# A change to a kernel

A Trainium2 kernel in Tile. Each change is traced through the code before it is run; then its result is given, and at the end why.

## The inputs

From the reference program:

~~~python
D_MODEL = 1024
BATCH = 1
SEQ = 256
DEPTH = 1
D_RNN = 1024
RNN_BLOCKS = 16
RNN_BW = D_RNN // RNN_BLOCKS
CONV_W = 4
LRU_C = 8.0
N_HEADS = 16
N_KV = 4
HEAD_DIM = 64
GROUP = N_HEADS // N_KV
WINDOW = 128
BLOCK_Q = 128
Q_DIM = N_HEADS * HEAD_DIM
KV_DIM = N_KV * HEAD_DIM
N_EXPERTS = 32
TOP_K = 4
D_FF = 1024
SWIGLU_LIMIT = 7.0
SWIGLU_ALPHA = 1.702
MOE_BLOCK = 128
EPS = 1e-6
SPLITS = (D_RNN, D_RNN, Q_DIM, KV_DIM, KV_DIM, D_MODEL, D_MODEL)
D_IN = sum(SPLITS)
kernel_name = "hybrid_rglru_swa_sink_moe_block"
_drawn_inputs = setup_inputs
def setup_inputs(seed: int = 0) -> dict:
    key = jax.random.key(seed)
    ks = jax.random.split(key, 24)
    f32 = jnp.float32
    L = DEPTH
    def nrm(k, shape, scale):
        return jax.random.normal(k, shape, f32) * scale
    def gain(k, shape):
        return 1.0 + 0.05 * jax.random.normal(k, shape, f32)
    u = jax.random.uniform(ks[12], (L, D_RNN), f32, 0.9, 0.999)
    sig = u ** (1.0 / LRU_C)
    rg_lambda = jnp.log(sig) - jnp.log1p(-sig)
    return {
        "x": nrm(ks[0], (BATCH, SEQ, D_MODEL), 1.0),
        "c": nrm(ks[1], (BATCH, D_MODEL), 1.0),
        "w_ada": nrm(ks[2], (L, D_MODEL, 6 * D_MODEL), 0.5 * D_MODEL ** -0.5),
        "b_ada": nrm(ks[3], (L, 6 * D_MODEL), 0.02),
        "norm_pre_mix": gain(ks[4], (L, D_MODEL)),
        "norm_post_mix": gain(ks[5], (L, D_MODEL)),
        "norm_pre_ffn": gain(ks[6], (L, D_MODEL)),
        "norm_post_ffn": gain(ks[7], (L, D_MODEL)),
        "w_in": nrm(ks[8], (L, D_MODEL, D_IN), D_MODEL ** -0.5),
        "b_in": nrm(ks[9], (L, D_IN), 0.02),
        "conv_w": nrm(ks[10], (L, CONV_W, D_RNN), CONV_W ** -0.5),
        "conv_b": nrm(ks[11], (L, D_RNN), 0.02),
        "rg_w_a": nrm(ks[13], (L, RNN_BLOCKS, RNN_BW, RNN_BW), RNN_BW ** -0.5),
        "rg_b_a": nrm(ks[14], (L, D_RNN), 0.02),
        "rg_w_x": nrm(ks[15], (L, RNN_BLOCKS, RNN_BW, RNN_BW), RNN_BW ** -0.5),
        "rg_b_x": nrm(ks[16], (L, D_RNN), 0.02),
        "rg_lambda": rg_lambda,
        "attn_sinks": nrm(ks[17], (L, N_HEADS), 0.5),
        "w_o_rnn": nrm(ks[18], (L, D_RNN, D_MODEL), D_RNN ** -0.5),
        "w_o_attn": nrm(ks[19], (L, Q_DIM, D_MODEL), Q_DIM ** -0.5),
        "w_out": nrm(ks[20], (L, D_MODEL, D_MODEL), D_MODEL ** -0.5),
        "router_w": nrm(ks[21], (L, D_MODEL, N_EXPERTS), D_MODEL ** -0.5),
        "router_b": nrm(ks[22], (L, N_EXPERTS), 0.01),
        "moe_w1": nrm(jax.random.fold_in(ks[23], 0), (L, N_EXPERTS, D_MODEL, 2 * D_FF), D_MODEL ** -0.5),
        "moe_b1": nrm(jax.random.fold_in(ks[23], 1), (L, N_EXPERTS, 2 * D_FF), 0.02),
        "moe_w2": nrm(jax.random.fold_in(ks[23], 2), (L, N_EXPERTS, D_FF, D_MODEL), D_FF ** -0.5),
        "moe_b2": nrm(jax.random.fold_in(ks[23], 3), (L, N_EXPERTS, D_MODEL), 0.02),
    }
def setup_inputs(seed=0):
    import zlib
    import numpy as np
    out = dict(_drawn_inputs(seed))
    spreads = {}
    factors = {'norm_post_ffn': 4.123,
     'rg_b_a': 8.0,
     'rg_b_x': 8.0,
     'attn_sinks': 4.331,
     'router_b': 3.359,
     'moe_b1': 8.0,
     'moe_b2': 8.0}
    for name, (base, spread) in spreads.items():
        noise = np.random.default_rng([zlib.crc32(name.encode()), seed]).standard_normal(out[name].shape)
        drawn = base * np.exp(spread * noise) if base else spread * noise
        out[name] = __import__('jax').numpy.asarray(drawn.astype(out[name].dtype))
    for name, factor in factors.items():
        out[name] = (out[name] * factor).astype(out[name].dtype)
    return out
~~~

## The kernel

This version passes the check below. Parts that the changes do not touch are left out, as marked.

~~~python
import math
from contextlib import ExitStack
import concourse.bass as bass
import concourse.tile as tile
from concourse import mybir
from concourse._compat import with_exitstack
F32 = mybir.dt.float32
I32 = mybir.dt.int32
AF = mybir.ActivationFunctionType
OP = mybir.AluOpType
AX = mybir.AxisListType
ENG = mybir.EngineType
P = 128
D = 1024
S = 256
KC = D // P
NH = 16
E = 32
CAP = 64
NR = S // CAP
# ... lines 21 to 23 left out
RING = 14
NEG = -1.0e30
BIG = 3.0e38
VEC = {}
_o = 0
for _n, _w in (("b_ada", 48), ("n_pre_mix", 8), ("n_post_mix", 8), ("n_pre_ffn", 8), ("n_post_ffn", 8),
               ("b_xr", 8), ("b_gr", 8), ("b_q", 8), ("b_k", 2), ("b_ga_r", 8), ("b_ga_a", 8),
               ("cw0", 8), ("cw1", 8), ("cw2", 8), ("cw3", 8), ("cb", 8), ("rba", 8), ("rbx", 8), ("lam", 8)):
    VEC[_n] = (_o, _w)
    _o += _w
NVEC = _o
# ... lines 35 to 41 stand in the diff
    big = ctx.enter_context(tc.tile_pool(name="big", bufs=1))
    ring = ctx.enter_context(tc.tile_pool(name="ring", bufs=RING))
    tmp = ctx.enter_context(tc.tile_pool(name="tmp", bufs=12))
    sm = ctx.enter_context(tc.tile_pool(name="sm", bufs=2))
    def wtile(src, shape):
        t = ring.tile([P] + list(shape), F32, name="w", tag="w")
        nc.sync.dma_start(out=t, in_=src)
# ... lines 49 to 92 stand in the diff
    ada = consts.tile([P, 48], F32, name="ada")
    def ada_tile(i, js):
        wt = wtile(w_ada[i], (2, D))
# ... lines 96 to 167 stand in the diff
    nc.vector.tensor_scalar(lt[:, 1], lt[:, 0], 2.0, None, op0=OP.add)
    nc.vector.reciprocal(lt[:, 1], lt[:, 1])
    nc.vector.tensor_tensor(lt[:, 0], lt[:, 0], lt[:, 1], op=OP.mult)
    nc.vector.tensor_tensor(lt[:, 1], lt[:, 0], lt[:, 0], op=OP.mult)
    nc.vector.tensor_scalar(lt[:, 2], lt[:, 1], 1.0 / 17, 1.0 / 15, op0=OP.mult, op1=OP.add)
    for n in (13, 11, 9, 7, 5, 3, 1):
        nc.vector.tensor_tensor(lt[:, 2], lt[:, 2], lt[:, 1], op=OP.mult)
        nc.vector.tensor_scalar(lt[:, 2], lt[:, 2], 1.0 / n, None, op0=OP.add)
    nc.vector.scalar_tensor_tensor(lt[:, 2], lt[:, 2], 2.0, lt[:, 0], op0=OP.mult, op1=OP.mult)
    nc.vector.tensor_scalar(lt[:, 3], v("lam"), -1.0, 0.0, op0=OP.mult, op1=OP.max)
# ... lines 178 to 224 stand in the diff
        for blk, gs in ((0, (0, 1, 2, 3)), (1, (0, 1)), (1, (2, 3))):
            n = P * (blk + 1)
            nd = nd0 if blk == 0 else nd1
            bb = [bank((len(gs), n)) for _ in range(2)]
            for i, g in enumerate(gs):
# ... lines 230 to 236 stand in the diff
                nc.vector.tensor_reduce(mx[:, blk, half * 4 + gs[0]:half * 4 + gs[0] + len(gs)], t, axis=AX.X,
                                        op=OP.max)
                tiles[blk, half, gs[0]] = t
        skp = sink[:, pr * 8:pr * 8 + 8]
        nm = sm.tile([P, 2, 8], F32, name="nm")
        es = sm.tile([P, 2, 8], F32, name="es")
        den = sm.tile([P, 2, 8], F32, name="den")
        nc.vector.tensor_tensor(mx, mx, skp[:, None, :].to_broadcast([P, 2, 8]), op=OP.max)
        nc.vector.tensor_scalar(nm, mx, -1.0, None, op0=OP.mult)
        nc.vector.tensor_tensor(es, nm, skp[:, None, :].to_broadcast([P, 2, 8]), op=OP.add)
        nc.scalar.activation(es, es, AF.Exp)
        for (blk, half, g0), t in tiles.items():
            for i in range(t.shape[1]):
                h = half * 4 + g0 + i
                nc.scalar.activation(t[:, i], t[:, i], AF.Exp, bias=nm[:, blk, h:h + 1],
                                     accum_out=den[:, blk, h:h + 1])
        nc.vector.tensor_tensor(den, den, es, op=OP.add)
        nc.vector.reciprocal(den, den)
        for (blk, half, g0), t in tiles.items():
            ng, n = t.shape[1], t.shape[2]
            h = half * 4 + g0
            nc.gpsimd.tensor_tensor(t, t, den[:, blk, h:h + ng, None].to_broadcast([P, ng, n]), op=OP.mult)
        return tiles
    def apply(pr, tiles):
        for blk in range(2):
            o = bank((4, P))
            for kb in range(blk + 1):
                for half in range(2):
                    b = bank((4, P))
                    for g in range(4):
                        t = tiles[blk, half, 0 if blk == 0 else g // 2 * 2]
                        gi = g if blk == 0 else g % 2
                        nc.tensor.transpose(b[:, g], t[:, gi, kb * P:(kb + 1) * P], ident)
                    pT = t2((4, P))
                    if half == 0:
                        nc.scalar.activation(pT, b, AF.Copy)
                    else:
                        nc.vector.tensor_copy(pT, b)
                    kv = pr * 2 + half
# ... lines 276 to 412 stand in the diff
        pms = []
        for t in range(2):
            pm = t2((4, CAP), name="pm")
# ... lines 416 to 422 stand in the diff
                f = 2 * i + n
                for t in range(2):
                    nc.tensor.matmul(ps[:, n], ht[:, t, f * P:(f + 1) * P], pms[t].rearrange("p a b -> p (a b)"),
                                     start=t == 0, stop=t == 1)
            nc.scalar.activation(xg[:, 2 * i:2 * i + 2].rearrange("p f e s -> p f (e s)"), ps, AF.Copy)
        return xg
    def gather1(e, r):
        xg = t2((KC, CAP), name="xg1")
        ps = psum.tile([P, KC, CAP], F32, name="cb", tag="cb", bufs=2)
        pms = []
        for t in range(2):
            pm = t2((CAP,), name="pm")
            nc.vector.tensor_scalar(pm, iota[:, r * CAP:(r + 1) * CAP], pos[:, t, e:e + 1], None, op0=OP.is_equal)
# ... lines 436 to 441 left out
    def first(e, xk, w1t, aT):
# ... lines 443 to 445 left out
        for o, base in ((g, 0), (l, D)):
# ... lines 447 to 457 left out
        nc.scalar.activation(s, gl, AF.Sigmoid, scale=ALPHA)
# ... lines 459 to 461 left out
        ps = psum.tile([P, 4, P], F32, name="m", tag="m", bufs=1)
# ... lines 463 to 465 left out
    def second(e, r, aT, w2t):
        pg = t2((2, 2, CAP), name="pg")
        for t in range(2):
            nc.vector.tensor_scalar(pg[:, t], iota[:, None, r * CAP:(r + 1) * CAP].to_broadcast([P, 2, CAP]),
                                    pos[:, t, e:e + 1], gate[:, t, e:e + 1], op0=OP.is_equal, op1=OP.mult)
        ps = psum.tile([P, 2, P], F32, name="m", tag="m", bufs=1)
        for t in range(2):
            nc.tensor.transpose(ps[:, t], pg[:, t].rearrange("p a b -> p (a b)"), ident)
        G = t2((S,), name="G")
        nc.scalar.activation(G, ps.rearrange("p a b -> p (a b)"), AF.Copy)
        y = psum.tile([P, 512], F32, name="y", tag="y", bufs=1)
        for k in range(KC):
            lhs = aT[:, k % 4, (k // 4) * 64:(k // 4 + 1) * 64]
            for h in range(2):
                nc.tensor.matmul(y[h * 64:(h + 1) * 64], lhs, w2t[k // 2][:, k % 2, h * 512:(h + 1) * 512],
# ... lines 481 to 495 stand in the diff
        with tc.If(n > r * CAP):
            body(r)
            if r + 1 < NR:
                more(n, r + 1, body)
    xgs = {0: gather4(0)}
    for e in range(E):
        w1t = [wtile(w1[e, k], (2 * D,)) for k in range(KC)]
        w2t = [wtile(w2[e, k], (2, D)) for k in range(4)]
        n = nc.values_load(cnt[:, e:e + 1], engines=engines, min_val=0, max_val=S,
                           skip_runtime_bounds_check_because="a count of the tokens")
        aT = t2((4, P), name="aT")
# ... lines 507 to 513 stand in the diff
        more(n, 1, one)
        if e % 4 == 2 and e + 2 < E:
# ... lines 516 to 531 stand in the diff
    from concourse.bass_utils import run_bass_kernel_spmd
    a = {k: np.asarray(z)[0] if k != "c" else np.asarray(z) for k, z in inputs.items()}
    def cols(z):
        return z.reshape(-1, P).T
    heads = []
    for pr in range(2):
        for g in range(4):
            heads += [8 * pr + g, 8 * pr + 4 + g]
    perm = np.concatenate([np.arange(h * 64, h * 64 + 64) for h in heads])
    w_in, b_in = a["w_in"], a["b_in"]
    cut = np.cumsum([0, D, D, D, 256, 256, D, D])
# ... lines 543 to 545 left out
    def pairs(w):
        n = w.shape[1] // 256
        return w.reshape(KC, P, n, 2, P).transpose(2, 1, 3, 0, 4)
    ada_order = [j for k in range(8) for j in (k, 8 + k)] + list(range(16, 48))
    w_ada = a["w_ada"].T.reshape(48, P, D)[ada_order].reshape(24, 2, P, D).transpose(0, 2, 1, 3)
    vecs = np.concatenate([cols(z) for z in (
        a["b_ada"], a["norm_pre_mix"], a["norm_post_mix"], a["norm_pre_ffn"], a["norm_post_ffn"],
        bi[0], bi[1], bi[2], bi[3], bi[5], bi[6], a["conv_w"][0], a["conv_w"][1], a["conv_w"][2], a["conv_w"][3],
        a["conv_b"], a["rg_b_a"], a["rg_b_x"], a["rg_lambda"])], axis=1)
    rows = np.concatenate([bi[4], a["attn_sinks"], a["router_b"]])[None]
    bd = np.zeros((P, 2, KC, P), np.float32)
    for i, nme in enumerate(("rg_w_a", "rg_w_x")):
        z = a[nme]
        for j in range(16):
            s = (j % 2) * 64
# ... lines 561 to 566 stand in the diff
        "rows": rows,
        "w_ada": w_ada,
        "w_g1": np.concatenate([wi[0], wi[1]], axis=1).reshape(KC, P, 2048),
        "w_qk": np.concatenate([pairs(wi[3]), pairs(wi[2])], axis=0),
        "w_v": wi[4].reshape(KC, P, S).transpose(1, 0, 2),
        "w_gate": np.concatenate([pairs(wi[5]), pairs(wi[6])], axis=0),
# ... lines 573 to 579 stand in the diff
        "w2": a["moe_w2"].reshape(E, 4, 2, P, D).transpose(0, 1, 3, 2, 4),
        "b2": a["moe_b2"],
    }
# ... lines 583 to 591 stand in the diff
~~~

## The check

Each version is built for the chip and then run in the instruction-level simulator with its race detector on. The run must end, and the outputs must be finite and agree with the reference within bounds. A version can fail by a data race, a semaphore race, a deadlock, NaN or inf, wrong values, a read of memory that it has not written, or a refusal by the build. The simulator fills memory that was never written with NaN and refuses most reads of bytes that still belong to an earlier tile. Tile gives a tile its slot at its first write; tiles of one tag take their slots in the order in which the code first writes them, while other ready work may be reordered; a deadlock over slots is found when the kernel is built.

## Change 1, to the kernel above

~~~diff
--- before.py
+++ after.py
@@ -35,7 +35,7 @@
 ROWS = {"v": (0, 256), "sink": (256, 16), "rb": (272, 32)}
 NROW = 304
 @with_exitstack
-def tile_hybrid_block(ctx: ExitStack, tc: tile.TileContext, xT, c, vecs, rows, w_ada, w_g1, w_qk, w_v, w_gate,
+def tile_hybrid_block(ctx: ExitStack, tc: tile.TileContext, x_in, xT, c, vecs, rows, w_ada, w_g1, w_qk, w_v, w_gate,
                       w_bd, w_or, w_oa, w_o, w_router, w1, b1, w2, b2, out):
     nc = tc.nc
     consts = ctx.enter_context(tc.tile_pool(name="consts", bufs=1))
@@ -49,44 +49,27 @@
         return t
     def t2(shape=(512,), parts=P, name="t2"):
         return tmp.tile([parts] + list(shape), F32, name=name, tag="t2")
-    x = big.tile([P, KC, S], F32, name="x", tag="x")
-    nc.sync.dma_start(out=x, in_=xT)
     cb = ring.tile([P, D], F32, name="cb", tag="w")
     nc.scalar.dma_start(out=cb, in_=bass.AP(tensor=c.tensor, offset=c.offset, ap=[[0, P], [1, D]]))
+    x = big.tile([P, 2, D], F32, name="x", tag="x")
+    nc.sync.dma_start(out=x, in_=x_in)
     vec = consts.tile([P, NVEC], F32, name="vec")
     nc.scalar.dma_start(out=vec, in_=vecs)
-    row = consts.tile([P, NROW], F32, name="row")
-    nc.scalar.dma_start(out=row, in_=bass.AP(tensor=rows.tensor, offset=rows.offset, ap=[[0, P], [1, NROW]]))
-    rw = consts.tile([P, KC, E], F32, name="rw")
-    nc.scalar.dma_start(out=rw, in_=w_router)
     def v(name, j=None):
         o, w = VEC[name]
         return vec[:, o:o + w] if j is None else vec[:, o + j:o + j + 1]
-    iota = consts.tile([P, S], F32, name="iota")
-    nc.gpsimd.iota(iota, pattern=[[1, S]], base=0, channel_multiplier=0, allow_small_or_imprecise_dtypes=True)
-    kmq = t2((S,), name="kmq")
-    nc.gpsimd.iota(kmq, pattern=[[1, S]], base=-P, channel_multiplier=-1, allow_small_or_imprecise_dtypes=True)
     nd0 = consts.tile([P, P], F32, name="nd0")
     nc.gpsimd.iota(nd0, pattern=[[1, P]], base=0, channel_multiplier=-1, allow_small_or_imprecise_dtypes=True)
     ident = consts.tile([P, P], F32, name="ident")
     nc.vector.tensor_scalar(ident, nd0, 0.0, None, op0=OP.is_equal)
-    before = consts.tile([P, P], F32, name="before")
-    nc.vector.tensor_scalar(before, nd0, 0.0, None, op0=OP.is_gt)
     ones = consts.tile([P, P], F32, name="ones")
     nc.vector.memset(ones, 1.0)
     eps = consts.tile([P, 1], F32, name="eps")
     nc.vector.memset(eps, EPS)
-    nc.gpsimd.affine_select(out=nd0, in_=nd0, pattern=[[-1, P]], compare_op=OP.is_ge, fill=NEG, base=0,
-                            channel_multiplier=1)
-    nd1 = consts.tile([P, S], F32, name="nd1")
-    nc.gpsimd.affine_select(out=nd1, in_=kmq, pattern=[[-1, S]], compare_op=OP.is_ge, fill=NEG, base=P,
-                            channel_multiplier=1)
-    nc.gpsimd.affine_select(out=nd1, in_=nd1, pattern=[[1, S]], compare_op=OP.is_ge, fill=NEG, base=-1,
-                            channel_multiplier=-1)
-    psA = tc.tile_pool(name="psA", bufs=8, space=bass.MemoryType.PSUM)
+    psA = tc.tile_pool(name="psA", bufs=1, space=bass.MemoryType.PSUM)
     psum_a = psA.__enter__()
-    def bank(shape=(512,), parts=P):
-        return psum_a.tile([parts] + list(shape), F32, name="b", tag="b")
+    def bank(shape=(512,), parts=P, tag="a"):
+        return psum_a.tile([parts] + list(shape), F32, name="b" + tag, tag=tag, bufs={"p": 3, "a": 5}[tag])
     sc_ = ring.tile([P, D], F32, name="sc_", tag="w")
     nc.scalar.activation(sc_, cb, AF.Sigmoid)
     nc.vector.tensor_tensor(sc_, cb, sc_, op=OP.mult)
@@ -96,72 +79,60 @@
         for n, j in enumerate(js):
             nc.vector.scalar_tensor_tensor(wt[:, n], wt[:, n], 1.0, sc_, op0=OP.mult, op1=OP.mult,
                                            accum_out=ada[:, j:j + 1])
-    def ada_done(j0, n, plus_one=None):
-        s = slice(j0, j0 + n)
+    def ada_bias(j0, n):
         o, _ = VEC["b_ada"]
-        nc.vector.tensor_tensor(ada[:, s], ada[:, s], vec[:, o + j0:o + j0 + n], op=OP.add)
-    def rstd_of(sq):
-        ss = bank((S,))
-        for k in range(KC):
-            nc.tensor.matmul(ss, ones, sq(k), start=k == 0, stop=k == KC - 1)
-        r = t2((S,))
-        nc.scalar.activation(r, ss, AF.Sqrt, bias=eps, scale=1.0 / D)
-        r2 = t2((S,))
-        nc.vector.reciprocal(r2, r)
-        return r2
-    sq = [t2((2, S)) for _ in range(4)]
-    for i in range(4):
-        nc.scalar.activation(sq[i], x[:, 2 * i:2 * i + 2], AF.Square)
-    r1 = rstd_of(lambda k: sq[k // 2][:, k % 2])
+        nc.vector.tensor_tensor(ada[:, j0:j0 + n], ada[:, j0:j0 + n], vec[:, o + j0:o + j0 + n], op=OP.add)
+    def rstd(ss, n):
+        r = sm.tile([P, 2], F32, name="rs")
+        nc.scalar.activation(r[:, :n], ss, AF.Sqrt, bias=eps, scale=1.0 / D)
+        nc.vector.reciprocal(r[:, :n], r[:, :n])
+        return r
+    ssq = consts.tile([P, 2], F32, name="ssq")
+    for t in range(2):
+        j = ring.tile([P, D], F32, name="junk", tag="w")
+        nc.scalar.activation(j, x[:, t], AF.Square, accum_out=ssq[:, t:t + 1])
+    rt = rstd(ssq, 2)
+    rb = bank((S,), tag="p")
+    for t in range(2):
+        nc.tensor.transpose(rb[:, t * P:(t + 1) * P], rt[:, t:t + 1].to_broadcast([P, P]), ident)
+    r1 = t2((S,))
+    nc.vector.tensor_copy(r1, rb)
     hT = big.tile([P, KC, S], F32, name="hT", tag="h")
     am = consts.tile([P, KC], F32, name="am")
-    g1b = [bank() for _ in range(7)]
-    g1b.append(None)
+    g1b = [bank(tag="p") for _ in range(3)] + [bank(tag="a") for _ in range(5)]
     for k in range(KC):
         ada_tile(k, (k, 8 + k))
+        if k == 0:
+            nc.sync.dma_start(out=hT, in_=xT)
         for j in (k, 8 + k):
-            ada_done(j, 1)
+            ada_bias(j, 1)
         nc.vector.scalar_tensor_tensor(am[:, k:k + 1], ada[:, 8 + k:9 + k], 1.0, v("n_pre_mix", k),
                                        op0=OP.add, op1=OP.mult)
-        nc.vector.scalar_tensor_tensor(hT[:, k], x[:, k], am[:, k:k + 1], r1, op0=OP.mult, op1=OP.mult)
+        nc.vector.scalar_tensor_tensor(hT[:, k], hT[:, k], am[:, k:k + 1], r1, op0=OP.mult, op1=OP.mult)
         nc.vector.tensor_scalar(hT[:, k], hT[:, k], ada[:, k:k + 1], None, op0=OP.add)
         wt = wtile(w_g1[k], (2048,))
-        if g1b[7] is None:
-            g1b[7] = bank()
         for f in range(16):
             nc.tensor.matmul(g1b[f // 2][:, (f % 2) * S:(f % 2 + 1) * S], wt[:, f * P:(f + 1) * P], hT[:, k],
                              start=k == 0 and f % 2 == 0, stop=k == KC - 1, skip_group_check=True)
-    xr = big.tile([P, KC, S + 3], F32, name="xr", tag="A")
-    nc.vector.memset(xr[:, :, 0:3], 0.0)
-    gr = big.tile([P, KC, S], F32, name="gr", tag="gr")
-    for f in range(8):
-        nc.scalar.activation(xr[:, f, 3:], g1b[f // 2][:, (f % 2) * S:(f % 2 + 1) * S], AF.Identity,
-                             bias=v("b_xr", f))
-    for f in range(8):
-        nc.vector.tensor_scalar(gr[:, f], g1b[4 + f // 2][:, (f % 2) * S:(f % 2 + 1) * S], v("b_gr", f), None,
-                                op0=OP.add)
-    qT = big.tile([P, KC, S], F32, name="qT", tag="q")
-    kT = big.tile([P, 2, S], F32, name="kT", tag="k")
-    vv = big.tile([P, 2, S], F32, name="vv", tag="v")
-    def proj_pair(wt, rhs, evac):
-        b = bank((2, S))
-        for n in range(2):
-            for k in range(KC):
-                nc.tensor.matmul(b[:, n], wt[:, n, k], rhs[:, k], start=k == 0, stop=k == KC - 1)
-            evac(n, b[:, n])
-    def ev_k(n, ps):
-        nc.scalar.activation(kT[:, n], ps, AF.Identity, bias=v("b_k", n))
-    proj_pair(wtile(w_qk[0], (2, KC, P)), hT, ev_k)
-    for i in range(4):
-        def ev_q(n, ps, i=i):
-            nc.vector.tensor_scalar(qT[:, 2 * i + n], ps, v("b_q", 2 * i + n), 0.125, op0=OP.add, op1=OP.mult)
-        proj_pair(wtile(w_qk[1 + i], (2, KC, P)), hT, ev_q)
-    wt = wtile(w_v, (KC, S))
-    for t in range(2):
-        b = bank((S,))
-        for k in range(KC):
-            nc.tensor.matmul(b, hT[:, k, t * P:(t + 1) * P], wt[:, k], start=k == 0, stop=k == KC - 1)
-        nc.vector.tensor_tensor(vv[:, t], b, row[:, 0:256], op=OP.add)
+    row = consts.tile([P, NROW], F32, name="row")
+    nc.scalar.dma_start(out=row, in_=bass.AP(tensor=rows.tensor, offset=rows.offset, ap=[[0, P], [1, NROW]]))
+    rw = consts.tile([P, KC, E], F32, name="rw")
+    nc.scalar.dma_start(out=rw, in_=w_router)
+    wbd = ring.tile([P, 2, KC, P], F32, name="wbd", tag="w")
+    nc.scalar.dma_start(out=wbd, in_=w_bd)
+    before = consts.tile([P, P], F32, name="before")
+    nc.vector.tensor_scalar(before, nd0, 0.0, None, op0=OP.is_gt)
+    iota = consts.tile([P, S], F32, name="iota")
+    nc.gpsimd.iota(iota, pattern=[[1, S]], base=0, channel_multiplier=0, allow_small_or_imprecise_dtypes=True)
+    kmq = t2((S,), name="kmq")
+    nc.gpsimd.iota(kmq, pattern=[[1, S]], base=-P, channel_multiplier=-1, allow_small_or_imprecise_dtypes=True)
+    nc.gpsimd.affine_select(out=nd0, in_=nd0, pattern=[[-1, P]], compare_op=OP.is_ge, fill=NEG, base=0,
+                            channel_multiplier=1)
+    nd1 = consts.tile([P, S], F32, name="nd1")
+    nc.gpsimd.affine_select(out=nd1, in_=kmq, pattern=[[-1, S]], compare_op=OP.is_ge, fill=NEG, base=P,
+                            channel_multiplier=1)
+    nc.gpsimd.affine_select(out=nd1, in_=nd1, pattern=[[1, S]], compare_op=OP.is_ge, fill=NEG, base=-1,
+                            channel_multiplier=-1)
     lt = consts.tile([P, 5, 8], F32, name="lt")
     nc.scalar.activation(lt[:, 0], v("lam"), AF.Abs)
     nc.scalar.activation(lt[:, 0], lt[:, 0], AF.Exp, scale=-1.0)
@@ -178,47 +149,89 @@
     nc.vector.tensor_tensor(lt[:, 2], lt[:, 2], lt[:, 3], op=OP.add)
     nc.vector.tensor_scalar(lt[:, 3], lt[:, 2], -8.0, None, op0=OP.mult)
     nc.vector.tensor_scalar(lt[:, 4], lt[:, 2], 8.0, None, op0=OP.mult)
-    wbd = wtile(w_bd, (2, KC, P))
-    for u in range(4):
-        xc = t2((2, S))
-        ba, bx = bank((2, S)), bank((2, S))
-        r_, i_, a_, th = t2((2, S)), t2((2, S)), t2((2, S)), t2((2, S))
+    xr = big.tile([P, KC, S + 3], F32, name="xr", tag="A")
+    nc.vector.memset(xr[:, :, 0:3], 0.0)
+    gr = big.tile([P, KC, S], F32, name="gr", tag="gr")
+    for f in range(8):
+        nc.scalar.activation(xr[:, f, 3:], g1b[f // 2][:, (f % 2) * S:(f % 2 + 1) * S], AF.Identity,
+                             bias=v("b_xr", f))
+    for f in range(8):
+        nc.vector.tensor_scalar(gr[:, f], g1b[4 + f // 2][:, (f % 2) * S:(f % 2 + 1) * S], v("b_gr", f), None,
+                                op0=OP.add)
+    qT = big.tile([P, KC, S], F32, name="qT", tag="q")
+    kT = big.tile([P, 2, S], F32, name="kT", tag="k")
+    vv = big.tile([P, 2, S], F32, name="vv", tag="v")
+    def proj_pair(wt, rhs, evac):
+        b = bank((2, S), tag="p")
         for n in range(2):
-            f = 2 * u + n
-            nc.vector.tensor_scalar(xc[:, n], xr[:, f, 0:S], v("cw0", f), v("cb", f), op0=OP.mult, op1=OP.add)
-            for w in range(1, 4):
-                nc.vector.scalar_tensor_tensor(xc[:, n], xr[:, f, w:w + S], v(f"cw{w}", f), xc[:, n],
-                                               op0=OP.mult, op1=OP.add)
-            nc.tensor.matmul(ba[:, n], wbd[:, 0, f], xc[:, n], start=True, stop=True)
-            nc.tensor.matmul(bx[:, n], wbd[:, 1, f], xc[:, n], start=True, stop=True)
-        for n in range(2):
-            f = 2 * u + n
-            nc.scalar.activation(r_[:, n], ba[:, n], AF.Sigmoid, bias=v("rba", f))
-            nc.scalar.activation(i_[:, n], bx[:, n], AF.Sigmoid, bias=v("rbx", f))
-        for n in range(2):
-            f = 2 * u + n
-            nc.scalar.activation(a_[:, n], r_[:, n], AF.Exp, scale=lt[:, 3, f:f + 1])
-            nc.scalar.activation(th[:, n], r_[:, n], AF.Tanh, scale=lt[:, 4, f:f + 1])
-        nc.vector.tensor_tensor(r_, a_, a_, op=OP.mult)
-        nc.vector.scalar_tensor_tensor(th, r_, 1.0, th, op0=OP.add, op1=OP.mult)
-        nc.scalar.activation(th, th, AF.Sqrt)
-        nc.vector.memset(th[:, :, 0:1], 1.0)
-        nc.gpsimd.tensor_tensor(i_, xc, i_, op=OP.mult)
-        nc.vector.tensor_tensor(i_, i_, th, op=OP.mult)
-        for n in range(2):
-            nc.vector.tensor_tensor_scan(xc[:, n], a_[:, n], i_[:, n], 0.0, op0=OP.mult, op1=OP.add)
-        g = gr[:, 2 * u:2 * u + 2]
-        nc.scalar.activation(a_, g, AF.Square)
-        nc.vector.tensor_scalar(a_, a_, 0.044715, 1.0, op0=OP.mult, op1=OP.add)
-        nc.gpsimd.tensor_tensor(a_, a_, g, op=OP.mult)
-        nc.scalar.activation(a_, a_, AF.Sigmoid, scale=2.0 * math.sqrt(2.0 / math.pi))
-        nc.gpsimd.tensor_tensor(a_, a_, g, op=OP.mult)
-        nc.vector.tensor_tensor(g, a_, xc, op=OP.mult)
+            for k in range(KC):
+                nc.tensor.matmul(b[:, n], wt[:, n, k], rhs[:, k], start=k == 0, stop=k == KC - 1)
+            evac(n, b[:, n])
+    def proj_k():
+        def ev(n, ps):
+            nc.vector.tensor_scalar(kT[:, n], ps, v("b_k", n), None, op0=OP.add)
+        proj_pair(wtile(w_qk[0], (2, KC, P)), hT, ev)
+    def proj_q(i):
+        def ev(n, ps):
+            nc.vector.tensor_scalar(qT[:, 2 * i + n], ps, v("b_q", 2 * i + n), 0.125, op0=OP.add, op1=OP.mult)
+        proj_pair(wtile(w_qk[1 + i], (2, KC, P)), hT, ev)
+    def proj_v():
+        wt = wtile(w_v, (KC, S))
+        for t in range(2):
+            b = bank((S,), tag="p")
+            for k in range(KC):
+                nc.tensor.matmul(b, hT[:, k, t * P:(t + 1) * P], wt[:, k], start=k == 0, stop=k == KC - 1)
+            nc.vector.tensor_tensor(vv[:, t], b, row[:, 0:256], op=OP.add)
+    def rnn_half(hf):
+        us = (2 * hf, 2 * hf + 1)
+        T = {}
+        for u in us:
+            xc, r_, i_, a_ = [t2((2, S)) for _ in range(4)]
+            T[u] = xc, r_, i_, a_
+            ba, bx = bank((2, S)), bank((2, S))
+            for n in range(2):
+                f = 2 * u + n
+                nc.vector.tensor_scalar(xc[:, n], xr[:, f, 0:S], v("cw0", f), v("cb", f), op0=OP.mult, op1=OP.add)
+                for w in range(1, 4):
+                    nc.vector.scalar_tensor_tensor(xc[:, n], xr[:, f, w:w + S], v(f"cw{w}", f), xc[:, n],
+                                                   op0=OP.mult, op1=OP.add)
+                nc.tensor.matmul(ba[:, n], wbd[:, 0, f], xc[:, n], start=True, stop=True)
+                nc.tensor.matmul(bx[:, n], wbd[:, 1, f], xc[:, n], start=True, stop=True)
+            for n in range(2):
+                f = 2 * u + n
+                nc.scalar.activation(r_[:, n], ba[:, n], AF.Sigmoid, bias=v("rba", f))
+                nc.scalar.activation(i_[:, n], bx[:, n], AF.Sigmoid, bias=v("rbx", f))
+            nc.gpsimd.tensor_tensor(i_, xc, i_, op=OP.mult)
+            g = gr[:, 2 * u:2 * u + 2]
+            z = t2((2, S))
+            nc.vector.tensor_tensor(z, g, g, op=OP.mult)
+            nc.vector.tensor_scalar(z, z, 0.044715, 1.0, op0=OP.mult, op1=OP.add)
+            nc.gpsimd.tensor_tensor(z, z, g, op=OP.mult)
+            nc.scalar.activation(z, z, AF.Sigmoid, scale=2.0 * math.sqrt(2.0 / math.pi))
+            nc.gpsimd.tensor_tensor(g, z, g, op=OP.mult)
+        for u in us:
+            xc, r_, i_, a_ = T[u]
+            for n in range(2):
+                f = 2 * u + n
+                nc.scalar.activation(a_[:, n], r_[:, n], AF.Exp, scale=lt[:, 3, f:f + 1])
+                nc.scalar.activation(r_[:, n], r_[:, n], AF.Tanh, scale=lt[:, 4, f:f + 1])
+            z = t2((2, S))
+            nc.vector.tensor_tensor(z, a_, a_, op=OP.mult)
+            nc.vector.scalar_tensor_tensor(r_, z, 1.0, r_, op0=OP.add, op1=OP.mult)
+        for u in us:
+            xc, r_, i_, a_ = T[u]
+            nc.scalar.activation(r_, r_, AF.Sqrt)
+            nc.vector.memset(r_[:, :, 0:1], 1.0)
+            nc.vector.tensor_tensor(i_, i_, r_, op=OP.mult)
+            for n in range(2):
+                nc.vector.tensor_tensor_scan(xc[:, n], a_[:, n], i_[:, n], 0.0, op0=OP.mult, op1=OP.add)
+            g = gr[:, 2 * u:2 * u + 2]
+            nc.vector.tensor_tensor(g, g, xc, op=OP.mult)
     slopes = [2.0 ** (-8.0 * (h + 1) / NH) for h in range(NH)]
     sink = row[:, 256:272]
-    att = {}
     def scores(pr):
         tiles = {}
+        hold = {half: ring.tile([P, 3, 512], F32, name="att", tag="w") for half in range(2)}
         mx = sm.tile([P, 2, 8], F32, name="mx")
         qs = lambda half, g, blk: qT[half * 64:(half + 1) * 64, pr * 4 + g, blk * P:(blk + 1) * P]
         ks = lambda half, n: kT[half * 64:(half + 1) * 64, pr, 0:n]
@@ -230,7 +243,7 @@
                 for half in range(2):
                     nc.tensor.matmul(bb[half][:, i], qs(half, g, blk), ks(half, n), start=True, stop=True)
             for half in range(2):
-                t = t2((len(gs), n))
+                t = hold[half][:, blk + gs[0] // 2].rearrange("p (g n) -> p g n", n=n)
                 for i, g in enumerate(gs):
                     nc.vector.scalar_tensor_tensor(t[:, i], nd[:, :n], slopes[pr * 8 + half * 4 + g], bb[half][:, i],
                                                    op0=OP.mult, op1=OP.add)
@@ -276,137 +289,156 @@
                     nc.tensor.matmul(o[half * 64:(half + 1) * 64], vv[:, kb, kv * 64:(kv + 1) * 64], pT,
                                      start=kb == 0, stop=kb == blk)
             nc.scalar.activation(qT[:, pr * 4:pr * 4 + 4, blk * P:(blk + 1) * P], o, AF.Copy)
-    for pr in range(2):
-        apply(pr, scores(pr))
-    sga = big.tile([P, KC, S], F32, name="sga", tag="A")
-    sgr = big.tile([P, KC, S], F32, name="sgr", tag="sgr")
-    for i in range(8):
-        dst, bn = (sgr, "b_ga_r") if i < 4 else (sga, "b_ga_a")
-        def ev_g(n, ps, i=i, dst=dst, bn=bn):
+    mgate = {}
+    def proj_gate(i):
+        if i % 4 == 0:
+            mgate[i // 4] = big.tile([P, KC, S], F32, name="mgate", tag="A" if i >= 4 else "sgr")
+        dst, bn = mgate[i // 4], "b_ga_a" if i >= 4 else "b_ga_r"
+        def ev(n, ps):
             f = 2 * (i % 4) + n
-            nc.scalar.activation(dst[:, f], ps, AF.Sigmoid, bias=v(bn, f))
-        proj_pair(wtile(w_gate[i], (2, KC, P)), hT, ev_g)
-    for i in range(8, 24):
-        ada_tile(i, (2 * i, 2 * i + 1))
-    ada_done(16, 32)
+            nc.vector.tensor_scalar(dst[:, f], ps, v(bn, f), None, op0=OP.add)
+        proj_pair(wtile(w_gate[i], (2, KC, P)), hT, ev)
+    proj_k()
+    proj_q(0)
+    proj_q(1)
+    rnn_half(0)
+    att0 = scores(0)
+    proj_q(2)
+    proj_q(3)
+    proj_v()
+    rnn_half(1)
+    for i in range(4):
+        proj_gate(i)
+    apply(0, att0)
+    att1 = scores(1)
+    for i in range(4, 8):
+        proj_gate(i)
+    apply(1, att1)
+    for m in mgate.values():
+        for i in range(2):
+            nc.scalar.activation(m[:, 4 * i:4 * i + 4], m[:, 4 * i:4 * i + 4], AF.Sigmoid)
+    mg = big.tile([P, KC, S], F32, name="mg", tag="h")
+    def mixed(i):
+        m = mg[:, 2 * i:2 * i + 2]
+        t = t2((2, S))
+        for n_, (w, src, g) in enumerate(((w_or, gr, mgate[0]), (w_oa, qT, mgate[1]))):
+            b = bank((2, S), tag="p")
+            wt = wtile(w[i], (2, KC, P))
+            for n in range(2):
+                for k in range(KC):
+                    nc.tensor.matmul(b[:, n], wt[:, n, k], src[:, k], start=k == 0, stop=k == KC - 1)
+            nc.vector.tensor_tensor(t if n_ else m, g[:, 2 * i:2 * i + 2], b, op=OP.mult)
+        nc.gpsimd.tensor_tensor(m, m, t, op=OP.add)
+    for i in range(4):
+        mixed(i)
+        for j in range(8 + 4 * i, 12 + 4 * i):
+            ada_tile(j, (2 * j, 2 * j + 1))
+    ada_bias(16, 32)
     gm = consts.tile([P, KC], F32, name="gm")
     nc.vector.tensor_tensor(gm, ada[:, 16:24], v("n_post_mix"), op=OP.mult)
     a2 = consts.tile([P, KC], F32, name="a2")
     nc.vector.scalar_tensor_tensor(a2, ada[:, 32:40], 1.0, v("n_pre_ffn"), op0=OP.add, op1=OP.mult)
     gf = consts.tile([P, KC], F32, name="gf")
     nc.vector.tensor_tensor(gf, ada[:, 40:48], v("n_post_ffn"), op=OP.mult)
-    mg = big.tile([P, KC, S], F32, name="mg", tag="h")
-    for i in range(4):
-        wr, wa = wtile(w_or[i], (2, KC, P)), wtile(w_oa[i], (2, KC, P))
-        m = mg[:, 2 * i:2 * i + 2]
-        t = t2((2, S))
-        br, ba = bank((2, S)), bank((2, S))
-        for n in range(2):
-            for k in range(KC):
-                nc.tensor.matmul(br[:, n], wr[:, n, k], gr[:, k], start=k == 0, stop=k == KC - 1)
-        for n in range(2):
-            for k in range(KC):
-                nc.tensor.matmul(ba[:, n], wa[:, n, k], qT[:, k], start=k == 0, stop=k == KC - 1)
-        nc.vector.tensor_tensor(m, sgr[:, 2 * i:2 * i + 2], br, op=OP.mult)
-        nc.vector.tensor_tensor(t, sga[:, 2 * i:2 * i + 2], ba, op=OP.mult)
-        nc.vector.tensor_tensor(m, m, t, op=OP.add)
-    mixb = []
-    ss = bank((S,))
-    for i in range(4):
-        b = bank((2, S))
-        wt = wtile(w_o[i], (2, KC, P))
-        for n in range(2):
-            for k in range(KC):
-                nc.tensor.matmul(b[:, n], wt[:, n, k], mg[:, k], start=k == 0, stop=k == KC - 1)
-        mixb.append(b)
-        q_ = t2((2, S))
-        nc.scalar.activation(q_, b, AF.Square)
-        for n in range(2):
-            nc.tensor.matmul(ss, ones, q_[:, n], start=i == 0 and n == 0, stop=i == 3 and n == 1)
-    def rstd(ss):
-        r = t2((S,))
-        nc.scalar.activation(r, ss, AF.Sqrt, bias=eps, scale=1.0 / D)
-        r2 = t2((S,))
-        nc.vector.reciprocal(r2, r)
-        return r2
-    rm = rstd(ss)
-    ss = bank((S,))
-    for k in range(KC):
-        t = t2((S,))
-        nc.vector.scalar_tensor_tensor(t, mixb[k // 2][:, k % 2], gm[:, k:k + 1], rm, op0=OP.mult, op1=OP.mult)
-        nc.gpsimd.tensor_tensor(x[:, k], x[:, k], t, op=OP.add)
-        q_ = t2((S,))
-        nc.scalar.activation(q_, x[:, k], AF.Square)
-        nc.tensor.matmul(ss, ones, q_, start=k == 0, stop=k == KC - 1)
-    r3 = rstd(ss)
-    h2 = big.tile([P, KC, S], F32, name="h2", tag="A")
-    for k in range(KC):
-        nc.vector.scalar_tensor_tensor(h2[:, k], x[:, k], a2[:, k:k + 1], r3, op0=OP.mult, op1=OP.mult)
-        nc.vector.tensor_scalar(h2[:, k], h2[:, k], ada[:, 24 + k:25 + k], None, op0=OP.add)
-    lb = bank((2, E))
-    for t in range(2):
-        for k in range(KC):
-            nc.tensor.matmul(lb[:, t], h2[:, k, t * P:(t + 1) * P], rw[:, k], start=k == 0, stop=k == KC - 1)
-    ht = big.tile([P, 2, D], F32, name="ht", tag="h")
-    for t in range(2):
+    def spread(dst, col, get):
         for i in range(2):
-            b = bank()
+            b = get()
             for n in range(4):
-                nc.tensor.transpose(b[:, n * P:(n + 1) * P], h2[:, 4 * i + n, t * P:(t + 1) * P], ident)
-            if i == 0:
-                nc.scalar.activation(ht[:, t, i * 512:(i + 1) * 512], b, AF.Copy)
-            else:
-                nc.vector.tensor_copy(ht[:, t, i * 512:(i + 1) * 512], b)
+                k = 4 * i + n
+                nc.tensor.transpose(b[:, n * P:(n + 1) * P], col[:, k:k + 1].to_broadcast([P, P]), ident)
+            nc.scalar.activation(dst(i), b, AF.Copy)
+    wo = [wtile(w_o[i], (2, D)) for i in range(4)]
+    rws = big.tile([P, 2, D], F32, name="rws", tag="gr")
+    spread(lambda i: rws[:, 0, i * 512:(i + 1) * 512], gm, bank)
+    spread(lambda i: rws[:, 1, i * 512:(i + 1) * 512], a2, bank)
+    sh2 = [t2(name="sh2") for _ in range(2)]
+    spread(lambda i: sh2[i], ada[:, 24:32], bank)
+    b2s = [t2(parts=E, name="b2s") for _ in range(2)]
+    for i in range(2):
+        nc.scalar.dma_start(out=b2s[i], in_=b2[:, i * 512:(i + 1) * 512])
+    b1s = big.tile([E, 2 * D], F32, name="b1s", tag="sgr")
+    nc.scalar.dma_start(out=b1s, in_=b1)
+    ht = big.tile([P, 2, D], F32, name="ht", tag="q")
+    h2T = big.tile([P, 2, KC, P], F32, name="h2T", tag="A")
+    ff = big.tile([P, 2, D], F32, name="ff", tag="h")
     lg = consts.tile([P, 2, E + 4], F32, name="lg")
     nc.vector.memset(lg[:, :, E:], -BIG)
-    nc.vector.tensor_tensor(lg[:, :, :E], lb, row[:, None, 272:304].to_broadcast([P, 2, E]), op=OP.add)
     top = consts.tile([P, 2, 8], F32, name="top")
     mk = consts.tile([P, 2, E + 4], F32, name="mk")
     nv = consts.tile([P, 2], F32, name="nv")
     gate = consts.tile([P, 2, E], F32, name="gate")
+    mask = consts.tile([P, 2, E], F32, name="mask")
+    pos = consts.tile([P, 2, E], F32, name="pos")
     den = consts.tile([P, 2], F32, name="den_g")
-    for t in range(2):
+    sums = consts.tile([P, 2, 4], F32, name="sums")
+    cnt = consts.tile([1, E], I32, name="cnt")
+    mixb = {}
+    def w_out(t, h):
+        b = mixb[t, h] = bank(tag="a")
+        for k in range(KC):
+            nc.tensor.matmul(b, mg[:, k, t * P:(t + 1) * P], wo[k // 2][:, k % 2, h * 512:(h + 1) * 512],
+                             start=k == 0, stop=k == KC - 1)
+        j = t2()
+        nc.scalar.activation(j, b, AF.Square, accum_out=sums[:, t, h:h + 1])
+    def after(t):
+        nc.vector.tensor_tensor(sums[:, t, 0:1], sums[:, t, 0:1], sums[:, t, 1:2], op=OP.add)
+        r = rstd(sums[:, t, 0:1], 1)
+        for h in range(2):
+            s = slice(h * 512, (h + 1) * 512)
+            m = t2()
+            nc.vector.scalar_tensor_tensor(m, mixb[t, h], r[:, 0:1], rws[:, 0, s], op0=OP.mult, op1=OP.mult)
+            nc.vector.tensor_tensor(x[:, t, s], x[:, t, s], m, op=OP.add)
+            nc.scalar.activation(m, x[:, t, s], AF.Square, accum_out=sums[:, t, 2 + h:3 + h])
+        nc.vector.tensor_tensor(sums[:, t, 2:3], sums[:, t, 2:3], sums[:, t, 3:4], op=OP.add)
+        r = rstd(sums[:, t, 2:3], 1)
+        lb = bank((E,), tag="p")
+        for h in range(2):
+            s = slice(h * 512, (h + 1) * 512)
+            nc.vector.scalar_tensor_tensor(ht[:, t, s], x[:, t, s], r[:, 0:1], rws[:, 1, s], op0=OP.mult, op1=OP.mult)
+            nc.vector.tensor_tensor(ht[:, t, s], ht[:, t, s], sh2[h], op=OP.add)
+            b = bank((4, P), tag="p")
+            for n in range(4):
+                nc.tensor.transpose(b[:, n], ht[:, t, (4 * h + n) * P:(4 * h + n + 1) * P], ident)
+            nc.scalar.activation(h2T[:, t, 4 * h:4 * h + 4], b, AF.Copy)
+            for k in range(4 * h, 4 * h + 4):
+                nc.tensor.matmul(lb, h2T[:, t, k], rw[:, k], start=k == 0, stop=k == KC - 1)
+        nc.vector.tensor_tensor(lg[:, t, :E], lb, row[:, 272:304], op=OP.add)
         nc.vector.max(out=top[:, t], in_=lg[:, t, :E])
-    nc.vector.memset(top[:, :, 4:8], -BIG)
-    nc.vector.tensor_scalar(nv, top[:, :, 0], -1.0, None, op0=OP.mult)
-    for t in range(2):
+        nc.vector.tensor_scalar(nv[:, t:t + 1], top[:, t, 0:1], -1.0, None, op0=OP.mult)
+        nc.vector.memset(top[:, t, 4:8], -BIG)
         nc.vector.match_replace(out=mk[:, t], in_to_replace=top[:, t], in_values=lg[:, t], imm_value=BIG)
+        nc.vector.tensor_scalar(mask[:, t], mk[:, t, :E], 1.0e38, None, op0=OP.is_ge)
+        pb = bank((E,), tag="p")
+        nc.tensor.matmul(pb, before, mask[:, t], start=True, stop=t == 0)
+        if t:
+            nc.tensor.matmul(pb, ones, mask[:, 0], start=False, stop=True)
+        nc.vector.scalar_tensor_tensor(pos[:, t], pb, 1.0, mask[:, t], op0=OP.add, op1=OP.mult)
+        nc.vector.tensor_scalar(pos[:, t], pos[:, t], -1.0, None, op0=OP.add)
         nc.scalar.activation(gate[:, t], lg[:, t, :E], AF.Exp, bias=nv[:, t:t + 1])
-    mask = consts.tile([P, 2, E], F32, name="mask")
-    nc.vector.tensor_scalar(mask, mk[:, :, :E], 1.0e38, None, op0=OP.is_ge)
-    for t in range(2):
         nc.vector.scalar_tensor_tensor(gate[:, t], gate[:, t], 1.0, mask[:, t], op0=OP.mult, op1=OP.mult,
                                        accum_out=den[:, t:t + 1])
-    nc.vector.reciprocal(den, den)
+        nc.vector.reciprocal(den[:, t:t + 1], den[:, t:t + 1])
+        nc.vector.tensor_scalar(gate[:, t], gate[:, t], den[:, t:t + 1], None, op0=OP.mult)
+    w_out(0, 0)
+    w_out(0, 1)
+    w_out(1, 0)
+    w_out(1, 1)
+    after(0)
+    after(1)
+    pb = bank((E,), 1, tag="p")
     for t in range(2):
-        nc.vector.tensor_scalar(gate[:, t], gate[:, t], den[:, t:t + 1], None, op0=OP.mult)
-    pb = bank((3, E))
-    nc.tensor.matmul(pb[:, 0], before, mask[:, 0], start=True, stop=True)
-    nc.tensor.matmul(pb[:, 1], before, mask[:, 1], start=True, stop=False)
-    nc.tensor.matmul(pb[:, 1], ones, mask[:, 0], start=False, stop=True)
-    nc.tensor.matmul(pb[:, 2], ones, mask[:, 0], start=True, stop=False)
-    nc.tensor.matmul(pb[:, 2], ones, mask[:, 1], start=False, stop=True)
-    cnt = consts.tile([1, E], I32, name="cnt")
-    nc.vector.tensor_copy(cnt, pb[0:1, 2])
-    pos = consts.tile([P, 2, E], F32, name="pos")
-    nc.vector.scalar_tensor_tensor(pos, pb[:, 0:2], 1.0, mask, op0=OP.add, op1=OP.mult)
-    nc.vector.tensor_scalar(pos, pos, -1.0, None, op0=OP.add)
-    b2s = ring.tile([E, D], F32, name="b2s", tag="w")
-    nc.scalar.dma_start(out=b2s, in_=b2)
-    b1s = big.tile([E, 2 * D], F32, name="b1s", tag="q")
-    nc.scalar.dma_start(out=b1s, in_=b1)
-    gb = bank((S,), E)
+        nc.tensor.matmul(pb, ones[:, 0:1], mask[:, t], start=t == 0, stop=t == 1)
+    nc.vector.tensor_copy(cnt, pb)
+    gb = bank((S,), E, tag="p")
     for t in range(2):
         nc.tensor.transpose(gb[:, t * P:(t + 1) * P], gate[:, t], ident)
     gT = t2((S,), E)
     nc.vector.tensor_copy(gT, gb)
-    ff = big.tile([P, KC, S], F32, name="ff", tag="gr")
-    for i in range(4):
-        b = bank((2, S))
-        for n in range(2):
-            f = 2 * i + n
-            nc.tensor.matmul(b[:, n], b2s[:, f * P:(f + 1) * P], gT, start=True, stop=True)
-        nc.scalar.activation(ff[:, 2 * i:2 * i + 2], b, AF.Copy)
+    for t in range(2):
+        for h in range(2):
+            b = bank(tag="a")
+            nc.tensor.matmul(b, gT[:, t * P:(t + 1) * P], b2s[h], start=True, stop=True)
+            nc.scalar.activation(ff[:, t, h * 512:(h + 1) * 512], b, AF.Copy)
     psA.__exit__(None, None, None)
     psum = ctx.enter_context(tc.tile_pool(name="psB", bufs=1, space=bass.MemoryType.PSUM))
     def gather4(b):
@@ -416,7 +448,7 @@
             nc.vector.tensor_tensor(pm, iota[:, None, 0:CAP].to_broadcast([P, 4, CAP]),
                                     pos[:, t, 4 * b:4 * b + 4, None].to_broadcast([P, 4, CAP]), op=OP.is_equal)
             pms.append(pm)
-        xg = big.tile([P, KC, 4, CAP], F32, name="xg", tag="sgr" if b % 2 else "A")
+        xg = big.tile([P, KC, 4, CAP], F32, name="xg", tag="A" if b % 2 else "gr")
         for i in range(4):
             ps = psum.tile([P, 2, 4 * CAP], F32, name="cb", tag="cb", bufs=2)
             for n in range(2):
@@ -481,15 +513,13 @@
                                  start=k == 0, stop=k == KC - 1)
         ys = t2(name="ys")
         nc.scalar.activation(ys, y, AF.Copy)
-        for i in range(2):
-            bb = [psum.tile([P, 2, S], F32, name="cb", tag="cb", bufs=2) for _ in range(2)]
-            for n in range(2):
-                for h in range(2):
-                    f = 2 * i + n
-                    nc.tensor.matmul(bb[h][:, n], ys[h * 64:(h + 1) * 64, f * P:(f + 1) * P],
-                                     G[h * 64:(h + 1) * 64], start=True, stop=True)
+        for t in range(2):
+            bb = [psum.tile([P, 512], F32, name="cb", tag="cb", bufs=2) for _ in range(2)]
             for h in range(2):
-                d = ff[:, 4 * h + 2 * i:4 * h + 2 * i + 2]
+                nc.tensor.matmul(bb[h], G[h * 64:(h + 1) * 64, t * P:(t + 1) * P], ys[h * 64:(h + 1) * 64],
+                                 start=True, stop=True)
+            for h in range(2):
+                d = ff[:, t, h * 512:(h + 1) * 512]
                 nc.vector.tensor_tensor(d, d, bb[h], op=OP.add)
     engines = [ENG.PE, ENG.Activation, ENG.DVE]
     def more(n, r, body):
@@ -507,7 +537,7 @@
         xcur = xgs[e // 4]
         first(e, lambda k: xcur[:, k, e % 4], w1t, aT)
         if e == 0:
-            held = {r: consts.tile([P, 4, P], F32, name=f"aT{r}") for r in range(1, NR)}
+            held = {r: big.tile([P, 4, P], F32, name=f"aT{r}", tag={1: "k", 2: "v"}.get(r, "aT3")) for r in range(1, NR)}
         def one(r):
             x1 = gather1(e, r)
             first(e, lambda k: x1[:, k], w1t, held[r])
@@ -516,16 +546,20 @@
             xgs[e // 4 + 1] = gather4(e // 4 + 1)
         second(e, 0, aT, w2t)
         more(n, 1, lambda r: second(e, r, held[r], w2t))
-    ss = psum.tile([P, S], F32, name="y", tag="y", bufs=1)
-    for k in range(KC):
-        q_ = t2((S,))
-        nc.scalar.activation(q_, ff[:, k], AF.Square)
-        nc.tensor.matmul(ss, ones, q_, start=k == 0, stop=k == KC - 1)
-    rf = rstd(ss)
-    for k in range(KC):
-        nc.vector.scalar_tensor_tensor(ff[:, k], ff[:, k], gf[:, k:k + 1], rf, op0=OP.mult, op1=OP.mult)
-        nc.vector.tensor_tensor(ff[:, k], ff[:, k], x[:, k], op=OP.add)
-        nc.sync.dma_start(out=out[:, k], in_=ff[:, k])
+    gfr = [t2(name="gfr") for _ in range(2)]
+    spread(lambda i: gfr[i], gf, lambda: psum.tile([P, 512], F32, name="m", tag="m", bufs=1))
+    for t in range(2):
+        for h in range(2):
+            j = t2()
+            nc.scalar.activation(j, ff[:, t, h * 512:(h + 1) * 512], AF.Square, accum_out=sums[:, t, h:h + 1])
+        nc.vector.tensor_tensor(sums[:, t, 0:1], sums[:, t, 0:1], sums[:, t, 1:2], op=OP.add)
+        r = rstd(sums[:, t, 0:1], 1)
+        for h in range(2):
+            s = slice(h * 512, (h + 1) * 512)
+            o = t2()
+            nc.vector.scalar_tensor_tensor(o, ff[:, t, s], r[:, 0:1], gfr[h], op0=OP.mult, op1=OP.mult)
+            nc.vector.tensor_tensor(o, o, x[:, t, s], op=OP.add)
+            nc.sync.dma_start(out=out[t * P:(t + 1) * P, s], in_=o)
 def kernel(**inputs):
     import numpy as np
     import concourse.bacc as bacc
@@ -561,6 +595,7 @@
             bd[s:s + 64, i, j // 2, s:s + 64] = z[j]
     halves = lambda z: np.concatenate([z[..., 0::2], z[..., 1::2]], axis=-1)
     arrays = {
+        "x": a["x"].reshape(2, P, D).transpose(1, 0, 2),
         "xT": a["x"].T.reshape(KC, P, S).transpose(1, 0, 2),
         "c": a["c"],
         "vecs": vecs,
@@ -573,7 +608,7 @@
         "w_bd": bd,
         "w_or": pairs(a["w_o_rnn"]),
         "w_oa": pairs(a["w_o_attn"][perm]),
-        "w_o": pairs(a["w_out"]),
+        "w_o": a["w_out"].reshape(4, 2, P, D).transpose(0, 2, 1, 3),
         "w_router": a["router_w"].reshape(KC, P, E).transpose(1, 0, 2),
         "w1": halves(a["moe_w1"]).reshape(E, KC, P, 2 * D),
         "b1": halves(a["moe_b1"]),
@@ -583,9 +618,8 @@
     arrays = {f"in_{k}_dram": np.ascontiguousarray(z) for k, z in arrays.items()}
     nc = bacc.Bacc("TRN2", target_bir_lowering=False, num_devices=1)
     args = [nc.dram_tensor(k, z.shape, F32, kind="ExternalInput").ap() for k, z in arrays.items()]
-    args.append(nc.dram_tensor("out_0_dram", (P, KC, S), F32, kind="ExternalOutput").ap())
+    args.append(nc.dram_tensor("out_0_dram", (S, D), F32, kind="ExternalOutput").ap())
     with tile.TileContext(nc) as tc:
         tile_hybrid_block(tc, *args)
     r = run_bass_kernel_spmd(nc, [arrays], core_ids=[0])
-    o = r.results[0]["out_0_dram"]
-    return np.ascontiguousarray(o.transpose(1, 0, 2).reshape(D, S).T)[None]
+    return r.results[0]["out_0_dram"][None]
~~~

### Trace

1. Hunks in order.
- Signature: new `x_in`.
- Prologue: `x` becomes token-major `[P, 2, D]`; `psA` splits into tags `p` (3) and `a` (5); mask constants move later.
- Norm 1: `ssq`, `rt`, transposes into `rb`; `hT` is loaded from `xT` and scaled in place; `g1b` takes all 8 banks; `wbd` joins tag `w`.
- RNN: `rnn_half(hf)` with `T` and `z` in tag `t2` (12 slots); `scores` keeps tiles in `hold` (tag `w`, 14 slots).
- Middle: `mgate` (tags `sgr`, `A`), `mixed`, `spread`, `rws` (`gr`), `ht` (`q`), `h2T` (`A`), `ff` (`h`), `b1s` (`sgr`), `w_out`, `after`.
- MoE: `xg` tags, token-major `second`, `held` in tags `k`, `v`, `aT3`.
- Tail and host: `gfr`, `out` as `(S, D)`, new `w_o` layout.

2. PSUM pool: 3 + 5 banks is 8. Tag `p` first writes: `rb`, then `g1b[0..2]`. `g1b[2]` needs the slot of `rb`, whose only reader is `tensor_copy(r1, rb)`, which needs no bank. `g1b[3..7]` fill tag `a`. Per bank, `start=k == 0 and f % 2 == 0` clears the bits once; `f` odd at `k = 0` finds them clear and overwrites, the idiom of disjoint columns given in the Trainium skill, PSUM — Partial Sum Buffer. `proj_k` takes a `p` bank after the `xr` evacuations `f = 0, 1`, and these depend on the k-loop alone.

3. Norm 1. `x[p, t]` is token `t*128 + p`. The transpose of `rt[:, t:t+1]` broadcast gives `rb[j, t*128 + p] = rt[p, t]`, matching the token axis of `hT`. The operand steps 0 only in its free dim, dim 0 steps one row. The Trainium skill does not say whether a transpose input may step 0; this stays open. `hT` is written whole by the DMA at `k == 0`, before its first read.

4. Tag `w`, does a long-lived tile block the ring? `sc_` lives until `ada_tile(23)`, `wbd` until `rnn_half(1)`. `hold` of `scores(0)` lives until `apply(0)`: `sc_`, `wbd` and two `hold` make 4 of 14; the q, v and gate weights between are freed by matmuls on `p` banks, each evacuated at once. `hold` is `[P, 3, 512]`, 6 KiB, below the 8 KiB slot. Index `blk + gs[0] // 2` gives 0, 1, 2; shapes 4×128, 2×256, 2×256 are 512 each, so no two share bytes. In the MoE, 8 + 4 weights live in 14 slots.

5. Tag `t2` in `rnn_half`: 8 tiles of `T` stay live, each `z` is freed by the op that follows it; with `r1` and `kmq` at worst the count is 8 + 2 + 1 of 12. Values: `r_` is read by `Exp` before `Tanh` overwrites it in place; `g` becomes gelu, then `g * xc`. The product `xc * i_` precedes the scan that overwrites `xc`. GpSimd operands `i_`, `xc`, `z`, `g`, `m`, `t` are all SBUF. Tag `a`: `ba`, `bx` are read in the same trip; `apply` holds `o` plus one `b` at a time, under 5.

6. Single-slot tags of `big`, each first write against the last read of the tile before.
- `A`: `xr` (last read `rnn_half(1)`), `mgate[1]` (`proj_gate(4)`, later), `h2T` (after `mixed`), `xg` of `b = 1` (after the router matmuls).
- `sgr`: `mgate[0]`, then `b1s` after `mixed(3)`. The DMA waits on the Activation queue for reads that precede it in the code.
- `h`: `hT` ends at `proj_gate(7)`, `mg` at `w_out(1, 1)`, `ff` is first written after `after(1)`.
- `gr`: `gr` ends in `mixed(3)`, `rws` ends in `after(1)`, `gather4(0)` follows. `gather4(2)` is issued at `e = 6`, after the readers `e = 0..3`; `gather4(1)` at `e = 2` uses `A`, not the live `gr` tile.
- `q`: `qT` ends in `mixed(3)`, then `ht`.
`apply(0)` overwrites `qT[:, 0:4]` after `scores(0)` read it; `scores(1)` reads `4:8`. No cycle forms.

7. `w_out` and `after`. `wo[i][p, j]` is row `i*256 + j*128 + p`, so `wo[k // 2][:, k % 2]` is chunk `k`, equal to `mg[:, k]`. `spread` writes `b[j, n*128 + p] = col[p, k]`, feature `k*128 + p` in every partition; six `a` banks, each copied out at once. Four `mixb` hold 4 of 5 `a` banks until `after`. `sums[:, t, 0:2]` are written by `w_out`, `2:4` in the `h` loop, both before their sums. Tag `p` in `after`: `b` (h = 0), `lb`, `b` (h = 1), `pb`; the group on `lb` runs `k = 0..7` while transposes go to another bank. `rs` has 2 slots: `rt` is long freed, the first `r` ends before the third is written. Each VectorE op has at most one PSUM input. `t2` holds `sh2` ×2, `b2s` ×2 and short tiles.

8. Routing. `max` writes `top[:, t]`, `nv` reads element 0, `4:8` become `-BIG`, matched by the four pad columns of `lg`. For `t = 0`, `pb` is one matmul with start and stop; for `t = 1` the total of `mask[:, 0]` is added. `cnt` is `[1, E]` from `ones[:, 0:1]` as a one-column stationary operand. `gT[:, t*P:(t+1)*P]` `[32, 128]` against `b2s[h]` `[32, 512]` gives `[128, 512]`, and the four trips cover `ff`.

9. `second`. `G[h*64 + s, token]` repeats the gate in both halves; `ys[h*64 + s, c]` is feature `h*512 + c`. So `bb[h]` is `[128 tokens, 512]` for `ff[:, t, h*512:(h+1)*512]`. Both operands start at partition `h*64`. The two row tiles write separate `cb` tiles, and both slots are freed by the adds before `t = 1`.

10. `held`. First writes lie inside `tc.If`, as before, but `held[1]` and `held[2]` now take the slots of `kT` and `vv`, last read in `scores(1)` and `apply(1)`, outside and before every `If`. They fit 2 KiB each. `first` writes them under `n > r * CAP`, and `second` reads under the same test. How a slot is handed over inside a conditional block is not in the printed lines; the Trainium skill does not say.

11. SBUF: `x`, `h`, `A`, `gr`, `q`, `sgr`, `k`, `v` keep their sizes; three `held` tiles leave `consts` (6 KiB), `aT3` adds 2 KiB, small tiles add under 200 bytes. The total falls.

12. Tail. `spread` uses tag `m` at one bank, 512 floats, copied before reuse. `out` rows `t*128..` and columns `s` cover `(256, 1024)` once. Host order `x, xT, c` matches the signature. The bias use of `b1s` in `first` is left out; its shape is unchanged.

13. Weighing. No step reached a failure. The open points are the step-0 transpose input and the slot handover of `held`, both of which would show as a build refusal. The riskiest traced access is the first write of `g1b[2]` into the bank of `rb`, closed by `nc.vector.tensor_copy(r1, rb)`. The version is expected to pass.

Verdict before the run: it passes the check (chance of passing: 66 in 100).

### Result

The version passed the check.

## Why change 1 passed

A near version deadlocked:

~~~text
DeadlockException: Deadlock detected!
Tile b1s_1430 (needed by I-1431, InstDMACopy from kernel.py::359) is waiting for a slot of tag 'sgr' of pool 'big' (bufs=1); all of that tag's slots are held by mgate_779.
Tile t2_757 (needed by I-758, InstTensorTensor from kernel.py::219) is waiting for a slot of tag 't2' (without tag= or offset=, a tile's tag is its name) of pool 'tmp' (bufs=12); all of that tag's slots are held by t2_566, t2_578, t2_582, t2_592, t2_596, t2_695, t2_696, t2_697, t2_698, t2_724, t2_725, t2_726.
[cut]
~~~

From that version to this one:

~~~diff
--- before.py
+++ after.py
@@ -232,4 +232,5 @@
     def scores(pr):
         tiles = {}
+        hold = {half: ring.tile([P, 3, 512], F32, name="att", tag="w") for half in range(2)}
         mx = sm.tile([P, 2, 8], F32, name="mx")
         qs = lambda half, g, blk: qT[half * 64:(half + 1) * 64, pr * 4 + g, blk * P:(blk + 1) * P]
@@ -243,5 +244,5 @@
                     nc.tensor.matmul(bb[half][:, i], qs(half, g, blk), ks(half, n), start=True, stop=True)
             for half in range(2):
-                t = t2((len(gs), n))
+                t = hold[half][:, blk + gs[0] // 2].rearrange("p (g n) -> p g n", n=n)
                 for i, g in enumerate(gs):
                     nc.vector.scalar_tensor_tensor(t[:, i], nd[:, :n], slopes[pr * 8 + half * 4 + g], bb[half][:, i],
~~~

The weak place was tag `t2` (`bufs=12`). The change puts `rnn_half(1)` between `att0 = scores(0)` and `apply(0, att0)`, so six score tiles stay live across it. The earlier kernel ran `apply(pr, scores(pr))` back to back, after the RNN, and that protected it.

The rule comes from the check and the code: tiles of one tag are first written in code order, so `pT` in `apply` cannot take a slot before the `z` tiles of `rnn_half(1)`.

In the near version `t = t2((len(gs), n))` put the scores in `t2`. The message lists 5 + 4 + 3 = 12 holders. By the spacing of their numbers against the code, they are five score tiles, the four `T` tiles of `u = 2`, and `xc`, `r_`, `i_` of `u = 3`. The sixth score tile (`blk = 0`, `half = 0`) is not listed; its last readers are the first four transposes of `apply`, which need only a bank. The waiter `t2_757` is `z` in `tensor_tensor(z, a_, a_, op=OP.mult)`, which is line 219 of the message. The other score tiles wait on `pT`, which comes after `z`, and that closes the cycle. `b1s_1430` waits downstream, since `mgate[0]` is last read in `mixed(3)`.

`hold = {half: ring.tile([P, 3, 512], F32, name="att", tag="w") ...}` moves the scores into 2 of the 14 `w` slots. `rnn_half` itself then needs 8 + 1 = 9 of the 12 slots. The chip: not run.

The trace in hindsight. Two statements were false, and neither changes a count. Step 1 says `wbd` joins tag `w`, but `wtile(w_bd, (2, KC, P))` already put it there; the change loads it earlier, and with `nc.scalar` instead of `nc.sync`. Step 5 says each `z` is freed by the op that follows it, but the `z` of the first loop lives through four more ops, until `nc.gpsimd.tensor_tensor(g, z, g, op=OP.mult)`. Steps 4 and 5 decided it: 4 long-lived tiles of 14 in `w`, and at most 8 + 2 + 1 = 11 of 12 in `t2`. Step 5 did not state that this count holds because `hold` takes the score tiles out of `t2`. Step 13 ranked `g1b[2]` as riskiest, while the near run broke on `t2`. The result settles, for build and simulator, the step-0 transpose input (step 3) and, for the build, the `held` handover inside `tc.If` (step 10); on the chip both are not run. Step 10 rested on unprinted builder behaviour, step 12 on the left-out lines of `first`.

To carry over. When a change moves other work between a producer and its consumer, count for each tag the tiles held across the gap plus the peak of the inserted work, in first-write order, against `bufs`. Include the scratch tile that the consumer needs before it can free the held ones.
